# A change to a kernel

A Trainium2 kernel in raw Bass. Each change is traced through the code before it is run; then its result is given, and at the end why.

## The inputs

From the reference program:

~~~python
D_MODEL = 1024
BATCH = 1
SEQ = 256
DEPTH = 1
CHUNK = 64
Q_BLOCK = 128
MEM_LEN = 256
D_MIX = D_MODEL
MLA_HEADS = 8
MLA_NOPE = 64
MLA_ROPE = 32
MLA_V = 64
MLA_WIDTH = MLA_HEADS * MLA_V
Q_LORA = 256
KV_LORA = 128
ROPE_THETA = 10000.0
CONV_CH = D_MIX - MLA_WIDTH
CONV_WIDTH = 31
IN_COLS = Q_LORA + KV_LORA + MLA_ROPE + 2 * CONV_CH
X_HEADS = 4
X_HEAD_DIM = D_MODEL // X_HEADS
N_EXPERTS = 32
TOP_K = 4
D_FF_EXPERT = D_MODEL
SWIGLU_LIMIT = 7.0
SWIGLU_ALPHA = 1.702
MOE_BLOCK = 256
NORM_EPS = 1e-5
MAX_OFFSET = 4096
kernel_name = "hybrid_mla_conformer_memxattn_moe"
_drawn_inputs = setup_inputs
def setup_inputs(seed: int = 0) -> dict:
    key = jax.random.key(seed)
    ks = jax.random.split(key, 32)
    f32 = jnp.float32
    L = DEPTH
    def w(k, shape, fan_in):
        return jax.random.normal(k, shape, f32) * (fan_in ** -0.5)
    def gain(k, shape):
        return 1.0 + 0.02 * jax.random.normal(k, shape, f32)
    def bias(k, shape):
        return 0.01 * jax.random.normal(k, shape, f32)
    x = jax.random.normal(ks[0], (BATCH, SEQ, D_MODEL), f32)
    mem = jax.random.normal(ks[1], (BATCH, MEM_LEN, D_MODEL), f32)
    offs = jax.random.randint(ks[2], (BATCH, 1), 0, MAX_OFFSET, dtype=jnp.int32)
    positions = offs + jnp.arange(SEQ, dtype=jnp.int32)[None, :]
    return {
        "x": x,
        "mem": mem,
        "positions": positions,
        "g_mix": gain(ks[3], (L, D_MODEL)),
        "w_in": w(ks[4], (L, D_MODEL, IN_COLS), D_MODEL),
        "g_q": gain(ks[5], (L, Q_LORA)),
        "w_uq": w(ks[6], (L, Q_LORA, MLA_HEADS * (MLA_NOPE + MLA_ROPE)), Q_LORA),
        "g_kv": gain(ks[7], (L, KV_LORA)),
        "w_ukv": w(ks[8], (L, KV_LORA, MLA_HEADS * (MLA_NOPE + MLA_V)), KV_LORA),
        "w_dw": w(ks[9], (L, CONV_WIDTH, CONV_CH), CONV_WIDTH),
        "b_dw": bias(ks[10], (L, CONV_CH)),
        "g_conv_ln": gain(ks[11], (L, CONV_CH)),
        "b_conv_ln": bias(ks[12], (L, CONV_CH)),
        "w_out": w(ks[13], (L, D_MIX, D_MODEL), D_MIX),
        "g_xattn": gain(ks[14], (L, D_MODEL)),
        "g_mem": gain(ks[15], (L, D_MODEL)),
        "w_xq": w(ks[16], (L, D_MODEL, D_MODEL), D_MODEL),
        "w_xkv": w(ks[17], (L, D_MODEL, 2 * D_MODEL), D_MODEL),
        "w_xo": w(ks[18], (L, D_MODEL, D_MODEL), D_MODEL),
        "g_ffn": gain(ks[19], (L, D_MODEL)),
        "w_router": w(ks[20], (L, D_MODEL, N_EXPERTS), D_MODEL),
        "b_router": bias(ks[21], (L, N_EXPERTS)),
        "w_up": w(ks[22], (L, N_EXPERTS, D_MODEL, 2 * D_FF_EXPERT), D_MODEL),
        "b_up": bias(ks[23], (L, N_EXPERTS, 2 * D_FF_EXPERT)),
        "w_down": w(ks[24], (L, N_EXPERTS, D_FF_EXPERT, D_MODEL), D_FF_EXPERT),
        "b_down": bias(ks[25], (L, N_EXPERTS, D_MODEL)),
        "g_final": gain(ks[26], (D_MODEL,)),
    }
def setup_inputs(seed=0):
    import zlib
    import numpy as np
    out = dict(_drawn_inputs(seed))
    spreads = {}
    factors = {'g_q': 4.188,
     'g_kv': 5.365,
     'b_conv_ln': 20.251,
     'g_xattn': 24.73,
     'b_up': 34.028,
     'b_down': 39.333,
     'g_final': 7.86,
     'b_dw': 8.0,
     'g_conv_ln': 7.451,
     'g_mem': 3.831,
     'g_ffn': 3.937,
     'b_router': 7.729}
    for name, (base, spread) in spreads.items():
        noise = np.random.default_rng([zlib.crc32(name.encode()), seed]).standard_normal(out[name].shape)
        drawn = base * np.exp(spread * noise) if base else spread * noise
        out[name] = __import__('jax').numpy.asarray(drawn.astype(out[name].dtype))
    for name, factor in factors.items():
        out[name] = (out[name] * factor).astype(out[name].dtype)
    return out
~~~

## The kernel

This version passes the check below. Parts that the changes do not touch are left out, as marked.

~~~python
import numpy as np
import concourse.bass as bass
from concourse import mybir
from contextlib import ExitStack
D = 1024
T = 256
M = 256
P = 128
KT = D // P
TT = T // P
CHUNK = 64
HEADS, NOPE, ROPE, VDIM = 8, 64, 32, 64
# ... lines 13 to 17 left out
IN_COLS = TOK_COLS + 2 * CONV
# ... lines 19 to 33 left out
SLAB = 2 * D
# ... lines 35 to 37 left out
BANK = 512
PART = 256
def trunk_jobs():
    jobs = [("u0", "a", "a"), ("rx", "v", "v"), ("u1", "v", "v"), ("cv0", "a", "v")]
    jobs += [("cqT", "v", "v"), ("ckvT", "v", "v"), ("krT", "a", "a"), ("rm", "v", "v"), ("cv1", "a", "v")]
    jobs += [(f"q{t}{h}", "a", "a") for t in range(2) for h in range(2)]
    jobs += [(f"kn{i}", "a", "a") for i in range(4)]
    jobs += [(f"v{t}", "a", "a") for t in range(2)]
    jobs += [("cv2", "a", "v")]
    jobs += [(f"qT{i}", "a", "a") for i in range(4)]
    jobs += [("cv3", "a", "v")]
    jobs += [(f"s0{i}", "v", "v") for i in range(2)]
    jobs += [(f"s1{i}", "v", "v") for i in range(4)]
    jobs += [(f"xk{i}", "a", "a") for i in range(4)]
    jobs += [(f"pT0{i}", "a", "a") for i in range(2)]
    jobs += [(f"pT1{i}", "a", "a") for i in range(4)]
    jobs += [("xv0", "a", "a")]
    jobs += [(f"oT{k}", "a", "a") for k in range(4)]
# ... lines 56 to 62 stand in the diff
    jobs += [(f"xo{i}", "a", "a") for i in range(4)]
    jobs += [("wo00", "v", "v"), ("wo01", "v", "v"), ("wo10", "v", "v"), ("tT00", "v", "v"), ("tT01", "v", "v")]
    jobs += [("wo11", "v", "v"), ("lp0", "v", "v"), ("tT10", "v", "v"), ("lg0", "v", "v"), ("tT11", "v", "v"), ("wo12", "v", "v")]
    jobs += [("tT12", "v", "v"), ("lp1", "a", "a"), ("lg1", "v", "v")]
    jobs += [("rank", "v", "v"), ("count", "v", "v"), ("meta", "v", "v"), ("gT", "a", "a")]
    return jobs
# ... lines 69 to 72 left out
def build_program(nc, x, mem, positions, g_mix, w_in, g_q, w_uq, g_kv, w_ukv, w_dw, b_dw, g_conv_ln,
                  b_conv_ln, w_out, g_xattn, g_mem, w_xq, w_xkv, w_xo, g_ffn, w_router, b_router,
# ... lines 75 to 80 left out
    with ctx:
        def sb(name, cols, dt=fp32):
            return ctx.enter_context(nc.sbuf_tensor(name, [P, cols], dt))
        def sem(name):
            return ctx.enter_context(nc.semaphore(name))
        ring = sb("ring", 2 * SLABS * SLAB)
        def slab(i, n=1):
            return ring[:, i * SLAB:(i + n) * SLAB]
# ... lines 89 to 96 left out
        low, end = carve(KT * IN_COLS, [
            ("uq", 2 * HEADS * QK), ("ukv", HEADS * (NOPE + VDIM)), ("cqT", 2 * T), ("ckvT", T),
            ("krow", TT * QK), ("mask", TT * T), ("sg", 2 * T), ("trig", 2 * TT * 16)])
        assert end <= 8 * SLAB
        high, end = carve(8 * SLAB, [
# ... lines 102 to 105 left out
        assert end <= 16 * SLAB
# ... lines 107 to 109 left out
        uq_sb = part("uq").rearrange("p (k n) -> p k n", k=2)
        ukv_sb = part("ukv").rearrange("p (h n) -> p h n", h=HEADS)
# ... lines 112 to 128 left out
        rtmp = part("S1")[:, 0:4 * HEADS * 16].rearrange("p (i h j) -> p i h j", i=4, h=HEADS)
        ktmp = part("S1")[:, 512:512 + 4 * TT * 16].rearrange("p (i a j) -> p i a j", i=4, a=TT)
        ttmp = part("S0")[:, 0:8 * TT * 16].rearrange("p (i a j) -> p i a j", i=8, a=TT)
        sq4 = part("qtok")[:, 0:CT * T].rearrange("p (c t) -> p c t", c=CT)
# ... lines 133 to 138 stand in the diff
        wout_sb = slab(4, 4).rearrange("p (k n) -> p k n", k=KT)
# ... lines 140 to 145 stand in the diff
        buf_m = sb("buf_m", KT * T)
        buf_k = sb("buf_k", KT * T)
        xs = buf_x[:, :].rearrange("p (a n) -> p a n", a=TT)
# ... lines 149 to 154 stand in the diff
        mem_sb = buf_k[:, :].rearrange("p (a n) -> p a n", a=TT)
        kTm = buf_k[:, :].rearrange("p (k m) -> p k m", k=KT)
        rows = buf_k[:, :].rearrange("p (a k q) -> p a k q", a=TT, k=KT)
# ... lines 158 to 161 left out
        gfin = slab(0)[:, 0:D]
# ... lines 163 to 185 left out
        before = buf_v[:, 512:512 + P]
# ... lines 187 to 204 left out
        out_sb = slab(2).rearrange("p (a n) -> p a n", a=TT)
        squared = slab(4).rearrange("p (i n) -> p i n", i=4)
        sums, half_mean, half_less = stat[:, 12:16], stat[:, 24:26], stat[:, 26:28]
        mean_less, fin_rstd = stat[:, 28:30], stat[:, 30:32]
        def out_part(t, h):
            return out_sb[:, t, h * BANK:(h + 1) * BANK]
        def gain_part(h):
            return gfin[:, h * BANK:(h + 1) * BANK]
        def total_part(t, h):
            return acc2[t][:, h * BANK:(h + 1) * BANK]
# ... lines 215 to 221 left out
        low_banks = [ctx.enter_context(nc.psum_tensor(f"bank{i}", [P, BANK], fp32)) for i in range(4)]
        acc2 = [ctx.enter_context(nc.psum_tensor(f"total{t}", [P, D], fp32)) for t in range(TT)]
        banks = [b[:, :] for b in low_banks] + [acc2[t][:, n * BANK:(n + 1) * BANK] for t in range(TT) for n in range(2)]
# ... lines 225 to 229 left out
        for name, first, last in JOBS:
            full_at[name] = (first, 1 + sum(1 for n, f, _ in JOBS[:job_at[name]] if f == first))
            drained_at[name] = (last, 1 + sum(1 for n, _, l in JOBS[:job_at[name]] if l == last))
        NDRAIN = {s: sum(1 for j in JOBS if j[2] == s) for s in "va"}
        bank_no = [TAIL_BANKS.get(name, i % 8) for i, (name, _, _) in enumerate(JOBS)]
        a, b = job_at["w11"], job_at["h2T00"]
        bank_no[a], bank_no[b] = bank_no[b], bank_no[a]
        def bank_of(job):
            return banks[bank_no[job_at[job]]]
        def wait_full(eng, job):
            eng.wait_ge(full[full_at[job][0]], full_at[job][1])
# ... lines 241 to 247 stand in the diff
        conv_step = sem("conv_step")
        conv_pool_step = sem("conv_pool_step")
        conv_prod_ready = sem("conv_product_ready")
# ... lines 251 to 274 left out
        zsq_sum_ready = sem("conv_square_blocks_summed")
        ln_ready = sem("conv_layernorm_ready")
        lnsig_ready = sem("conv_swish_sigmoid_ready")
# ... lines 278 to 283 stand in the diff
        x2_scale = sem("x2_scale_ready")
        half_ready = sem("x2_half_mean_ready")
        rows_ready = sem("expert_rows_ready")
# ... lines 287 to 347 left out
        kp = "(k p) n -> p k n"
        up_v = w_up
        down_v = w_down
        def group(p, i):
            return slab(p * SLABS + i * GROUP, GROUP)
# ... lines 353 to 360 left out
        def _(sp):
# ... lines 362 to 380 left out
            sp.dma_start(uq_sb, w_uq[0].rearrange(kp, p=P)).then_inc(loaded["uq"], 16)
            sp.dma_start(ukv_sb, w_ukv[0].rearrange("p (h n) -> p h n", h=HEADS)).then_inc(loaded["ukv"], 16)
            load_conv(2)
            load_conv(3)
            w_xkv_v = w_xkv[0].rearrange(kp, p=P)
            for i in range(2):
                sp.dma_start(wk_sb[:, 4 * i:4 * i + 4, :], w_xkv_v[:, 4 * i:4 * i + 4, 0:D]).then_inc(loaded[f"wk{i}"], 16)
            sp.dma_start(wr3, w_router[0].rearrange(kp, p=P)).then_inc(loaded["router"], 16)
            sp.dma_start(br_sb[:, :], b_router[0:1, :].broadcast_to([P, E])).then_inc(loaded["router"], 16)
            wait_drained(sp, "cv3")
            sp.dma_start(wv_sb, w_xkv_v[:, :, D:2 * D]).then_inc(loaded["wv"], 16)
# ... lines 392 to 403 stand in the diff
                sp.dma_start(group(p, UPS + i), down_v[e, :, i * WIDE:(i + 1) * WIDE]).then_inc(slabs_in[p][UPS + i], 16)
            wait_drained(sp, "oT3")
            sp.wait_ge(yconv_ready, 1)
            for i in range(DOWNS):
                load_down(0, 0, i)
# ... lines 409 to 416 stand in the diff
            load_up(0, 0, 1)
            wait_drained(sp, "xo3")
            load_up(1, 1, 0)
# ... lines 420 to 424 left out
            for h in range(2):
                sp.dma_start(y_sb[h * 64:h * 64 + E, :], b_down[0, :, h * BANK:(h + 1) * BANK]).then_inc(loaded["bdown"], 16)
# ... lines 427 to 432 left out
            def load_slab(w, e, p, i, part, half, signal):
                lo = part * WIDE + half * SLAB
                sp.dma_start(slab(p * SLABS + i * GROUP + half), w[e, :, lo:lo + SLAB]).then_inc(signal, 16)
# ... lines 436 to 451 left out
            def load_four(w, e, p, i, part):
                lo = part * 2 * WIDE
                sp.dma_start(slab(p * SLABS + i * 4, 4), w[e, :, lo:lo + 2 * WIDE]).then_inc(slabs_in[p][2 * i], 16)
# ... lines 455 to 482 left out
            for f in range(2):
                at = (KT - 2 + f) * D
                sp.dma_start(slab(2 * SLABS - 1)[:, f * D:(f + 1) * D], down_v[E - 1, :, at:at + D]).then_inc(last_down_in[3 + f], 16)
            sp.wait_ge(up_steps, n1 * UPS + 1)
            sp.dma_start(gfin, g_final.rearrange("(a n) -> a n", a=1).broadcast_to([P, D])).then_inc(loaded["late"], 16)
# ... lines 488 to 494 left out
        def _(pool):
# ... lines 496 to 551 left out
            with pool.Fori(0, E) as e:
# ... lines 553 to 555 left out
                g.tensor_tensor(passed, cap_row, cap_row, ALU.subtract).then_inc(passed_ready, 1)
                with pool.Fori(0, pool.snap(extra + 1)) as r:
# ... lines 558 to 560 left out
                    g.tensor_tensor(cols, table[:, bass.ds(e * 4, 4)], passed, ALU.subtract).then_inc(cols_ready, 1)
# ... lines 562 to 572 left out
        def _(act):
# ... lines 574 to 579 left out
            def root(dst, src, n):
                a.activation(dst, src, ACT.Sqrt, bias=eps[:, 0:1], scale=1.0 / n).then_inc(root_ready, 1)
            def drain(job, ins):
                ins.then_inc(drained["a"], 1)
# ... lines 584 to 601 left out
            drain("u0", a.activation(u_tok[:, 0, :], bank_of("u0")[:, 0:TOK_COLS], ACT.Copy, scale=stat[:, 0:1]))
# ... lines 603 to 626 left out
            def key_job(i):
                job = f"xk{i}"
                wait_full(act, job)
                drain(job, a.activation(kTm[:, 2 * i:2 * i + 2, :].rearrange("p k m -> p (k m)"),
                                        bank_of(job)[:, :], ACT.Copy))
            def value_job(i):
# ... lines 633 to 635 left out
                drain(job, a.activation(vm[:, n, t * BANK:(t + 1) * BANK], bank_of(job)[:, :], ACT.Copy))
            wait_full(act, "krT")
            drain("krT", a.activation(KTs[NOPE:QK, :, :],
                                      bank_of("krT")[NOPE:QK, 0:T].unsqueeze(1).broadcast_to([ROPE, HEADS, T]), ACT.Copy))
            gate_job(1)
            act.wait_ge(cq_scale, 1)
            for t in range(TT):
                for h in range(2):
                    job = f"q{t}{h}"
                    wait_full(act, job)
                    drain(job, a.activation(q_tok[:, t, 4 * h:4 * h + 4, :].rearrange("p h n -> p (h n)"),
                                            bank_of(job)[:, 0:4 * QK], ACT.Copy, scale=stat[:, 4 + t:5 + t]))
            for i in range(4):
                job = f"kn{i}"
                wait_full(act, job)
                a.activation(KTs[0:NOPE, 2 * i, :], bank_of(job)[0:64, 0:T], ACT.Copy)
                drain(job, a.activation(KTs[0:NOPE, 2 * i + 1, :], bank_of(job)[64:128, 0:T], ACT.Copy))
            for t in range(TT):
                job = f"v{t}"
                wait_full(act, job)
                drain(job, a.activation(Vs[:, t, :], bank_of(job)[:, :], ACT.Copy))
            gate_job(2)
            for i in range(4):
                job = f"qT{i}"
                wait_full(act, job)
                drain(job, a.activation(qTs[0:QK, 2 * i:2 * i + 2, :].rearrange("p h t -> p (h t)"),
                                        bank_of(job)[0:QK, :], ACT.Copy))
# ... lines 663 to 669 left out
            for i in range(2):
                job = f"pT0{i}"
                wait_full(act, job)
                drain(job, a.activation(PT_early[:, 4 * i:4 * i + 4, 0:P],
                                        bank_of(job)[:, :].rearrange("p (h q) -> p h q", h=4), ACT.Copy))
            for i in range(4):
                job = f"pT1{i}"
                early, g = i < 2, i % 2
                dst = PT_early[:, 4 * g:4 * g + 4, P:T] if early else PT_late[:, 4 * g:4 * g + 4, :]
                wait_full(act, job)
                drain(job, a.activation(dst, bank_of(job)[:, :].rearrange("p (h q) -> p h q", h=4), ACT.Copy))
            value_job(0)
            for k in range(4):
                job = f"oT{k}"
                wait_full(act, job)
                drain(job, a.activation(yT[:, k, :], bank_of(job)[:, 0:T], ACT.Copy))
# ... lines 686 to 694 left out
            for t in range(TT):
                wait_drained(act, f"w{t}1")
                a.activation(slab(13)[:, t * D:(t + 1) * D], xs[:, t, :], ACT.Square,
# ... lines 698 to 708 stand in the diff
                v = px[:, t].rearrange("p h m -> p (h m)")
                a.activation(v, v, ACT.Exp, scale=stat[:, 8 + t:9 + t]).then_inc(xe_ready, 1)
            for t in range(TT):
                for g in range(2):
                    job = f"xp{t}{g}"
                    wait_full(act, job)
                    drain(job, a.activation(ptx[:, 2 * g:2 * g + 2, :, t * P:(t + 1) * P],
                                            bank_of(job)[:, :].rearrange("p (h a q) -> p h a q", h=2, a=2), ACT.Copy))
            for i in range(4):
                job = f"xo{i}"
                wait_full(act, job)
                drain(job, a.activation(oT2[:, 2 * i:2 * i + 2, :].rearrange("p k t -> p (k t)"),
                                        bank_of(job)[:, :], ACT.Copy))
# ... lines 722 to 727 left out
            for n, (lo, hi) in enumerate(((0, 6), (6, KT))):
# ... lines 729 to 731 left out
                if n == 0:
                    act.wait_ge(x2_scale, 1)
                    a.activation(rows[:, 0].rearrange("p k q -> p (k q)"), xs[:, 0, :], ACT.Copy,
# ... lines 735 to 739 left out
            drain("lp1", a.activation(partial[:, 1, :], bank_of("lp1")[:, 0:P], ACT.Copy))
            a.activation(scrap[:, 2:3], eps[:, 0:1], ACT.Exp)
            act.wait_ge(x2_scale, 2)
            a.activation(rows[:, 1].rearrange("p k q -> p (k q)"), xs[:, 1, :], ACT.Copy,
# ... lines 744 to 746 left out
            a.activation(scrap[:, 0:1], eps[:, 0:1], ACT.Copy).then_inc(y_ready, 1)
            wait_drained(act, "meta")
            def gathered(b, bank):
                act.wait_ge(g_full, b + 1)
                a.activation(G_sb, banks[bank], ACT.Copy).then_inc(g_copied, 1)
            act.wait_ge(head_full, 1)
            a.activation(G_sb[:, 0:256], banks[2][:, 0:256], ACT.Copy).then_inc(head_copied, 1)
            act.wait_ge(g_full, 1)
            a.activation(G_sb[:, 256:512], banks[1][:, 0:256], ACT.Copy).then_inc(g_copied, 1)
            wait_full(act, "gT")
            a.activation(PT2[:, :], bank_of("gT")[:, 0:T], ACT.Copy).then_inc(pt_copied, 1)
            with act.Fori(0, E - 1) as e:
                extra = act.value_load(meta_i[0:1, bass.ds(e, 1)], min_val=0, max_val=T // CAP - 1)
                first = act.value_load(meta_i[0:1, bass.ds(e + E, 1)], min_val=0, max_val=E + T * TOPK // CAP)
                with act.Fori(0, act.snap(extra + 1)) as r:
# ... lines 762 to 764 left out
                    a.activation(U_sb[:, 0:BANK], banks[0], ACT.Copy).then_inc(u_by_a, 1)
# ... lines 766 to 770 left out
                    a.activation(PT2[:, :], banks[0][:, 0:T], ACT.Copy).then_inc(pt_copied, 1)
                    gathered(b + 1, 1)
                    act.wait_ge(down_steps, b * DOWNS + DOWNS)
                    a.activation(y_sb, banks[2], ACT.Copy).then_inc(y_ready, 1)
            extra = act.value_load(meta_i[0:1, E - 1:E], min_val=0, max_val=T // CAP - 1)
            first = act.value_load(meta_i[0:1, 2 * E - 1:2 * E], min_val=0, max_val=E + T * TOPK // CAP)
            with act.Fori(0, act.snap(extra + 1)) as r:
# ... lines 778 to 782 left out
                def copied(i):
                    lo, hi = PIECES[i]
                    act.wait_ge(last_up, r * 3 + (i + 1))
                    a.activation(U_sb[:, lo * P:hi * P], banks[UP_BANKS[i]][:, 0:(hi - lo) * P], ACT.Copy).then_inc(last_u, 1)
# ... lines 787 to 790 left out
                a.activation(PT2[:, :], banks[0][:, 0:T], ACT.Copy).then_inc(pt_copied, 1)
# ... lines 792 to 796 left out
                def copied_part(h):
                    act.wait_ge(last_down, r * 2 + (h + 1))
                    a.activation(y_sb[:, h * PART:(h + 1) * PART], banks[2 + h][:, 0:PART],
                                 ACT.Copy).then_inc(last_y, 1)
# ... lines 801 to 814 left out
                for t in range(TT):
                    act.wait_ge(fin_pre, r * 2 + (t + 1))
                    act.wait_ge(fin_scale, r * 2 + (t + 1))
                    a.activation(out_part(t, 0), out_part(t, 0), ACT.Copy, scale=fin_rstd[:, t:t + 1]).then_inc(fin_a, 1)
                gathered(b + 1, 1)
        @block.vector
        def _(dve):
# ... lines 822 to 841 left out
            def free(job, ins):
                ins.then_inc(drained["v"], 1)
# ... lines 844 to 849 left out
            def on_diagonal(dst, c):
                for t in range(TT):
                    v.tensor_scalar(dst[:, t, :], ident[:, :], stat[:, c + t:c + t + 1], None, ALU.mult).then_inc(diag_ready, 1)
# ... lines 853 to 887 left out
            for i in range(4):
# ... lines 889 to 892 left out
                else:
                    free("rx", ins)
            wait_full(dve, "u1")
            free("u1", v.tensor_scalar(u_tok[:, 1, :], bank_of("u1")[:, 0:TOK_COLS], stat[:, 1:2], None, ALU.mult))
# ... lines 897 to 899 left out
            def rotate(out1, out2, x1, x2, cos, sin, tmp):
# ... lines 901 to 904 left out
                link(v.tensor_tensor(out1, tmp[0], tmp[1], ALU.subtract))
# ... lines 906 to 917 left out
            def gated(c):
                dve.wait_ge(gate_sig, c + 1)
                free(f"cv{c}", v.tensor_tensor(z[:, c, TAPS - 1:], bank_of(f"cv{c}")[:, 0:T], sg[:, c % 2, :], ALU.mult))
# ... lines 921 to 923 left out
            def conv_taps(*pieces):
                for w, c in [(w, c) for at in range(max(len(ws) for c, ws in pieces))
                             for c, ws in pieces for w in ws[at:at + 1]]:
# ... lines 927 to 937 left out
            free("cqT", v.tensor_tensor(cqT, bank_of("cqT")[:, :].rearrange("p (k t) -> p k t", k=2),
                                        bc(vecs[:, 12:14], T), ALU.mult))
            wait_full(dve, "ckvT")
            free("ckvT", v.tensor_scalar(ckvT, bank_of("ckvT")[:, 0:T], vecs[:, 14:15], None, ALU.mult))
            dve.wait_ge(loaded["memT"], 16)
            wait_full(dve, "rm")
            for k in range(KT):
                ins = v.scalar_tensor_tensor(mT[:, k, :], mT[:, k, :], gm_sb[:, k:k + 1], bank_of("rm")[:, 0:T],
                                             ALU.mult, ALU.mult)
                if k == KT - 1:
                    free("rm", ins)
# ... lines 949 to 964 left out
            for t, S, keys, per in ((0, S0, P, 4), (1, S1, T, 2)):
                for i in range(HEADS // per):
# ... lines 967 to 969 left out
                    free(job, v.tensor_tensor(S[:, per * i:per * i + per, :],
# ... lines 971 to 973 left out
                v.tensor_tensor(S, S, bc(mx, keys), ALU.subtract).then_inc(s_ready, 1)
# ... lines 975 to 985 left out
            free("mean", v.tensor_tensor(acc, acc, bank_of("mean")[:, 0:T].unsqueeze(1).broadcast_to([P, CT, T]), ALU.subtract))
# ... lines 987 to 993 left out
            free("var", v.scalar_tensor_tensor(q, bank_of("var")[:, 0:T], EPS, q, ALU.add, ALU.mult))
# ... lines 995 to 1003 left out
            def channels(jobs, t, dst, gain, parts=range(2)):
                for i in parts:
                    job = f"{jobs}{t}{i}"
                    wait_full(dve, job)
                    free(job, v.tensor_tensor(dst[:, 4 * i:4 * i + 4, t * P:(t + 1) * P],
                                              bank_of(job)[:, :].rearrange("p (k t) -> p k t", k=4),
                                              bc(gain[:, 4 * i:4 * i + 4], P), ALU.mult))
            def attention_residual(t, n):
                job = f"w{t}{n}"
# ... lines 1013 to 1027 stand in the diff
                    wait_full(dve, job)
                    bk = bank_of(job)[:, :].rearrange("p (h m) -> p h m", h=2)
                    m2 = mx[:, 2 * g:2 * g + 2]
                    link(v.tensor_reduce(m2, bk, AX.X, ALU.max))
                    free(job, v.tensor_tensor(px[:, t, 2 * g:2 * g + 2, :], bk, bc(m2, M), ALU.subtract))
# ... lines 1033 to 1039 left out
            free("xv3", v.tensor_copy(vm[:, 1, BANK:2 * BANK], bank_of("xv3")[:, :]))
# ... lines 1041 to 1050 left out
            def residual(t, n):
# ... lines 1052 to 1055 left out
                free(job, v.tensor_tensor(s, bank_of(job)[:, 0:(hi - lo) * P], s, ALU.add))
            def columns(t, i):
# ... lines 1058 to 1060 left out
                free(job, v.tensor_tensor(tT[:, lo:hi, t * P:(t + 1) * P],
# ... lines 1062 to 1072 left out
            def top_four(t):
                job = f"lg{t}"
                wait_full(dve, job)
                free(job, v.scalar_tensor_tensor(lg[:, t, :], bank_of(job)[:, 0:E], stat[:, 10 + t:11 + t],
# ... lines 1077 to 1094 left out
            free("lp0", v.tensor_copy(partial[:, 0, :], bank_of("lp0")[:, 0:P]))
            columns(1, 0)
            dve.wait_ge(loaded["router"], 32)
# ... lines 1098 to 1108 left out
            v.tensor_tensor(top4, top8[:, :, 0:TOPK], top8[:, :, 0:1].broadcast_to([P, TT, TOPK]),
                            ALU.subtract).then_inc(top_ready, 1)
# ... lines 1111 to 1114 left out
            free("rank", v.scalar_tensor_tensor(pos_v, bank_of("rank")[:, 0:2 * E].rearrange("p (a e) -> p a e", a=TT),
                                                ABSENT, pick, ALU.add, ALU.mult))
            wait_full(dve, "count")
            free("count", v.tensor_tensor(over[0:E, :], limits[0:E, :],
# ... lines 1119 to 1123 left out
            free("meta", v.tensor_tensor(meta_i[0:1, :], bank_of("meta")[0:1, 0:2 * E], e_base[0:1, :], ALU.add))
# ... lines 1125 to 1136 left out
            dve.wait_ge(loaded["bup"], 16)
# ... lines 1138 to 1160 left out
            with dve.Fori(0, E - 1) as e:
# ... lines 1162 to 1164 left out
                with dve.Fori(0, dve.snap(extra + 1)) as r:
# ... lines 1166 to 1169 left out
                    v.tensor_copy(U_sb[:, BANK:2 * BANK], banks[1]).then_inc(u_by_v, 1)
# ... lines 1171 to 1191 left out
            with dve.Fori(0, dve.snap(extra + 1)) as r:
# ... lines 1193 to 1213 left out
                dve.wait_ge(loaded["late"], 16)
# ... lines 1215 to 1236 left out
        def _(pe):
            t_ = nc.tensor
            def begin(job):
                i = job_at[job]
                same = [j for j in range(i) if bank_no[j] == bank_no[i]]
                if same:
                    wait_drained(pe, JOBS[same[-1]][0])
                return bank_of(job)
            def end(job, ins):
                ins.then_inc(full[full_at[job][0]], 1)
# ... lines 1247 to 1275 left out
            def key_job(i):
                b = begin(f"xk{i}")
                for j in range(2):
                    for k in range(KT):
                        pe.wait_ge(loaded[f"wk{k // 4}"], 16)
                        at = (2 * i + j) * P
# ... lines 1282 to 1284 left out
            def value_job(i, ks=range(KT), b=None):
                b = b if ks[0] else begin(f"xv{i}")
                a, n = divmod(i, 2)
                pe.wait_ge(loaded["wv"], 16)
# ... lines 1289 to 1297 left out
            b = begin("cqT")
# ... lines 1299 to 1301 left out
            end("cqT", ins)
            b = begin("ckvT")
# ... lines 1304 to 1306 left out
            end("ckvT", ins)
            b = begin("krT")
# ... lines 1309 to 1311 left out
            end("krT", ins)
            pe.wait_ge(diag_ready, 2 * TT)
            end("rm", t_.matmul(begin("rm")[:, 0:T], ones[:, :], part("PT1")[:, T:2 * T], start=True, stop=True))
            conv_job(1)
            wait_drained(pe, "cqT")
            pe.wait_ge(loaded["uq"], 16)
            for t in range(TT):
                for h in range(2):
                    b = begin(f"q{t}{h}")
# ... lines 1321 to 1323 left out
                    end(f"q{t}{h}", ins)
            wait_drained(pe, "ckvT")
            pe.wait_ge(loaded["ukv"], 16)
            for i in range(4):
                b = begin(f"kn{i}")
                for h in range(2):
                    ins = t_.matmul(b[h * 64:(h + 1) * 64, 0:T], ukv_sb[:, 2 * i + h, 0:NOPE], ckvT, start=True, stop=True)
                end(f"kn{i}", ins)
            for t in range(TT):
                b = begin(f"v{t}")
                end(f"v{t}", t_.matmul(b[:, :], ckvT[:, t * P:(t + 1) * P], ukv_sb[:, :, NOPE:], start=True, stop=True))
            conv_job(2)
            pe.wait_ge(q_ready, TT)
            for i in range(4):
                b = begin(f"qT{i}")
# ... lines 1339 to 1341 left out
                end(f"qT{i}", ins)
# ... lines 1343 to 1345 left out
            for i in range(2):
                b = begin(f"s0{i}")
# ... lines 1348 to 1350 left out
                end(f"s0{i}", ins)
            for i in range(4):
                b = begin(f"s1{i}")
# ... lines 1354 to 1356 left out
                end(f"s1{i}", ins)
# ... lines 1358 to 1361 left out
            for i in range(2):
                b = begin(f"pT0{i}")
                for h in range(4):
                    ins = t_.transpose(b[:, h * P:(h + 1) * P], S0[:, 4 * i + h, :], ident[:, :])
                end(f"pT0{i}", ins)
            pe.wait_ge(p_ready, 2)
            for i in range(4):
                b = begin(f"pT1{i}")
# ... lines 1370 to 1372 left out
                end(f"pT1{i}", ins)
            value_job(0)
            wait_drained(pe, "pT13")
            for k in range(4):
                b = begin(f"oT{k}")
                for h in range(2):
                    at = (2 * k + h) * VDIM
                    t_.matmul(b[h * 64:(h + 1) * 64, 0:T], Vs[:, 0, at:at + VDIM], PT_early[:, 2 * k + h, :],
                              start=True, stop=False)
                for h in range(2):
                    at = (2 * k + h) * VDIM
                    ins = t_.matmul(b[h * 64:(h + 1) * 64, P:T], Vs[:, 1, at:at + VDIM], PT_late[:, 2 * k + h, :],
                                    start=False, stop=True)
                end(f"oT{k}", ins)
            pe.wait_ge(loaded["wout"], 16)
            wb = {}
            def attention_half(t, n):
                wb[t, n] = begin(f"w{t}{n}")
                for k in range(4):
                    wait_drained(pe, f"oT{k}")
                    t_.matmul(wb[t, n][:, :], yT[:, k, t * P:(t + 1) * P], wout_sb[:, k, n * BANK:(n + 1) * BANK],
# ... lines 1394 to 1397 left out
            b = begin("mean")
            pe.wait_ge(const_ready, N_CONST)
            pe.wait_ge(conv_sum_ready, 1)
            end("mean", t_.matmul(b[:, 0:T], mean_w[:, :], block_sum, start=True, stop=True))
            attention_half(1, 1)
            begun = value_job(1, range(2))
            b = begin("var")
            pe.wait_ge(zsq_sum_ready, 1)
            end("var", t_.matmul(b[:, 0:T], mean_w[:, :], block_sum, start=True, stop=True))
# ... lines 1407 to 1409 left out
            def conv_half(t, n, ks):
                for k in ks:
                    ins = t_.matmul(wb[t, n][:, :], yT[:, k, t * P:(t + 1) * P], wout_sb[:, k, n * BANK:(n + 1) * BANK],
                                    start=False, stop=k == KT - 1)
                if ks[-1] == KT - 1:
                    end(f"w{t}{n}", ins)
            def residual_transposes(t, i):
                wait_drained(pe, f"w{t}{i}")
                b = begin(f"h2T{t}{i}")
                for k in range(4):
# ... lines 1420 to 1434 stand in the diff
            residual_transposes(0, 0)
            residual_transposes(0, 1)
# ... lines 1437 to 1462 stand in the diff
                                            start=k == 0, stop=k == 1)
                    end(f"xs{t}{g}", ins)
            value_job(3)
            for t in range(TT):
                pe.wait_ge(px_ready, t + 1)
                for g in range(2):
                    b = begin(f"xp{t}{g}")
# ... lines 1470 to 1473 left out
                    end(f"xp{t}{g}", ins)
            wait_drained(pe, "xv3")
            for i in range(4):
                wait_drained(pe, ("xp10", "xp11")[i // 2])
                b = begin(f"xo{i}")
                for j in range(2):
                    for a in range(2):
                        c = 2 * i + j
# ... lines 1482 to 1489 stand in the diff
                b = b if ks[0] else begin(f"wo{t}{n}")
                for k in ks:
                    wait_drained(pe, f"xo{k // 2}")
                    ins = t_.matmul(b[:, 0:(hi - lo) * P], oT2[:, k, t * P:(t + 1) * P], wxo_sb[:, k, lo * P:hi * P],
                                    start=k == 0, stop=k == KT - 1)
                if ks[-1] == KT - 1:
                    end(f"wo{t}{n}", ins)
                return b
            def columns(t, i):
                wait_drained(pe, f"wo{t}{i}")
                b = begin(f"tT{t}{i}")
# ... lines 1501 to 1503 left out
                end(f"tT{t}{i}", ins)
            def partial_logits(t, ks=range(KT), b=None):
                b = b if ks[0] else begin(f"lp{t}")
                for k in ks:
# ... lines 1508 to 1510 left out
                if ks[-1] == KT - 1:
                    end(f"lp{t}", ins)
                return b
            def logits(t):
                b = begin(f"lg{t}")
                pe.wait_ge(router_set, N_ROUTER)
                end(f"lg{t}", t_.matmul(b[:, 0:E], partial[:, t, :], fold, start=True, stop=True))
            def residual_into_total(t, n):
                t_.matmul(banks[4 + 2 * t + n], ident[:, :], xs[:, t, n * BANK:(n + 1) * BANK], start=True, stop=False)
# ... lines 1520 to 1535 left out
            rank, count = begin("rank"), begin("count")
# ... lines 1537 to 1546 left out
            end("rank", t_.matmul(rank[:, E:2 * E], before[:, :], pick[:, 1, :], start=False, stop=True))
            end("count", t_.matmul(count[0:E, 0:1], pick[:, 1, :], ones[:, 0:1], start=False, stop=True))
            b = begin("meta")
# ... lines 1550 to 1552 left out
            end("meta", ins)
# ... lines 1554 to 1560 left out
            def columns_of_half(half, bank, signal):
                for c in range(2):
                    at = (2 * half + c) * P
                    ins = t_.transpose(banks[bank][:, c * P:(c + 1) * P], G_sb[:, at:at + P], ident[:, :])
# ... lines 1565 to 1609 left out
            b = begin("gT")
            pe.wait_ge(gates_ready, 1)
            t_.transpose(b[:, 0:P], gates2[:, 0, :], ident[:, :]).then_inc(pt_full, 1)
            end("gT", t_.transpose(b[:, P:T], gates2[:, 1, :], ident[:, :]))
            def up_products(w, bank, c0, c1, k, first, last):
# ... lines 1615 to 1646 left out
            def add_last_y(at, n):
                pe.wait_ge(y_ready, n + 1)
                pe.wait_ge(pt_copied, n + 1)
                if at == 0:
                    pe.wait_ge(loaded["bdown"], 32)
                combine()
            def expert(e, at, turns=0, rounds=None):
                p = at % 2
                extra, first = rounds or rounds_of(e)
                def wait_in(i):
                    if i in starts(at):
                        pe.wait_ge(slabs_in[p][i], transfers_into(at, i) * 16 + turns * 16)
# ... lines 1659 to 1705 left out
            def last_expert(p):
# ... lines 1707 to 1710 left out
                with pe.Fori(0, pe.snap(extra + 1)) as r:
# ... lines 1712 to 1745 left out
                    def last_down_rows(part, fs):
                        for f in fs:
# ... lines 1748 to 1751 left out
                            for h in range(2):
                                at = (part * KT + f) * BANK + h * PART
# ... lines 1754 to 1802 left out
~~~

## The check

Each version is built for the chip and then run in the instruction-level simulator with its race detector on. The run must end, and the outputs must be finite and agree with the reference within bounds. A version can fail by a data race, a semaphore race, a deadlock, NaN or inf, wrong values, a read of memory that it has not written, or a refusal by the build. The simulator fills memory that was never written with NaN and refuses most reads of bytes that still belong to an earlier tile.

## Change 1, to the kernel above

~~~diff
--- before.py
+++ after.py
@@ -56,7 +56,7 @@
     jobs += [("mean", "v", "v"), ("var", "a", "v"), ("xv1", "a", "a"), ("xv2", "a", "a")]
     jobs += [("w00", "v", "v"), ("w01", "v", "v"), ("w10", "v", "v"), ("h2T00", "v", "v"), ("h2T01", "v", "v")]
     jobs += [("h2T10", "v", "v"), ("w11", "v", "v"), ("h2T11", "v", "v")]
-    jobs += [(f"xq{i}", "a", "a") for i in range(4)]
+    jobs += [("xq0", "a", "a")] + [(f"xq{i}", "v", "v") for i in range(1, 7)]
     jobs += [(f"xs{t}{g}", "v", "v") for t in range(2) for g in range(2)]
     jobs += [("xv3", "v", "v")]
     jobs += [(f"xp{t}{g}", "a", "a") for t in range(2) for g in range(2)]
@@ -133,6 +133,7 @@
         rstd_t = part("u")[:, 0:T]
         block_sum = part("u")[:, T:2 * T]
         qT2 = slab(12).rearrange("p (k t) -> p k t", k=KT)
+        q_block = {(t, n): qT2[:, 4 * n:4 * n + 4, t * P:(t + 1) * P] for t in range(2) for n in range(2)}
         px = slab(13).rearrange("p (a h m) -> p a h m", a=TT, h=XH)
         ptx = slab(14).rearrange("p (h a q) -> p h a q", h=XH, a=M // P)
         wk_sb = slab(16, 4).rearrange("p (k n) -> p k n", k=KT)
@@ -140,6 +141,11 @@
         wv_sb = slab(0, 4).rearrange("p (k n) -> p k n", k=KT)
         wxq_sb = slab(16, 4).rearrange("p (k n) -> p k n", k=KT)
         wxo_sb = slab(18, 4).rearrange("p (k n) -> p k n", k=KT)
+        wq_block = {(i, n): wxq_sb[:, 4 * i:4 * i + 4, n * BANK:(n + 1) * BANK] for i in range(2) for n in range(2)}
+        wq_t1, wq_t2 = (slab(20 + i).rearrange("p (k n) -> p k n", k=4) for i in range(2))
+        wq_t3, wq_t4 = wq_block[0, 1], wq_block[0, 0]
+        q_s1, q_s2, q_s3, q_s4 = (slab(14)[:, i * BANK:(i + 1) * BANK].rearrange("p (k t) -> p k t", k=4) for i in range(4))
+        q_p1, q_u2 = (slab(15)[:, i * BANK:(i + 1) * BANK].rearrange("p (k t) -> p k t", k=4) for i in range(2))
         buf_v = slab(22)
         buf_x = slab(23)
         buf_f = sb("buf_f", KT * T)
@@ -149,6 +155,7 @@
         hT = buf_f[:, :].rearrange("p (k t) -> p k t", k=KT)
         yT = hT
         h2T = hT
+        h2_block = {(t, i): h2T[:, 4 * i:4 * i + 4, t * P:(t + 1) * P] for t in range(2) for i in range(2)}
         tT = hT
         mT = buf_m[:, :].rearrange("p (k t) -> p k t", k=KT)
         oT2 = mT
@@ -241,7 +248,7 @@
         def wait_drained(eng, job):
             eng.wait_ge(drained[drained_at[job][0]], drained_at[job][1])
         names = ["x0", "x1", "mem", "memT", "pos", "by_channel", "xT0", "xT1", "xT2", "xT3", "xT4", "wu0", "wu1", "wu2", "wu3", "wu4",
-                 "wc0", "wc1", "wc2", "wc3", "uq", "ukv", "wk0", "wk1", "wv", "wout", "wxq0", "wxq1", "wxo0", "wxo1", "bdown", "router", "bup", "late"]
+                 "wc0", "wc1", "wc2", "wc3", "uq", "ukv", "wk0", "wk1", "wv", "wout", "wxq", "wxo", "bdown", "router", "bup", "late"]
         loaded = {n: sem(f"loaded_{n}") for n in names}
         const_ready = sem("const_ready")
         v_chain = sem("vector_step")
@@ -278,6 +285,8 @@
         yconv_ready = sem("conv_output_ready")
         x1_squares = sem("x1_squares_summed")
         x1_scale = sem("x1_scale_ready")
+        wq_sums = sem("query_weight_sums_ready")
+        h2_sums = sem("query_input_sums_ready")
         xe_ready = sem("cross_exp_ready")
         px_ready = sem("cross_probs_ready")
         x2_squares = sem("x2_squares_summed")
@@ -392,12 +401,10 @@
             sp.dma_start(bup_sb[:, :], b_up).then_inc(loaded["bup"], 16)
             wait_drained(sp, "s13")
             sp.dma_start(wout_sb, w_out[0].rearrange(kp, p=P)).then_inc(loaded["wout"], 16)
-            w_xo_v = w_xo[0].rearrange(kp, p=P)
-            sp.dma_start(wxo_sb[:, 4:8, :], w_xo_v[:, 4:8, :]).then_inc(loaded["wxo1"], 16)
             wait_drained(sp, "xk3")
             w_xq_v = w_xq[0].rearrange(kp, p=P)
             for i in range(2):
-                sp.dma_start(wxq_sb[:, 4 * i:4 * i + 4, :], w_xq_v[:, 4 * i:4 * i + 4, :]).then_inc(loaded[f"wxq{i}"], 16)
+                sp.dma_start(wxq_sb[:, 4 * i:4 * i + 4, :], w_xq_v[:, 4 * i:4 * i + 4, :]).then_inc(loaded["wxq"], 16)
             def load_up(e, p, i):
                 sp.dma_start(group(p, i), up_v[e, :, i * WIDE:(i + 1) * WIDE]).then_inc(slabs_in[p][i], 16)
             def load_down(e, p, i):
@@ -409,8 +416,11 @@
             wait_drained(sp, "w11")
             load_up(0, 0, 2)
             load_up(0, 0, 3)
-            wait_drained(sp, "xq3")
-            sp.dma_start(wxo_sb[:, 0:4, :], w_xo_v[:, 0:4, :]).then_inc(loaded["wxo0"], 16)
+            w_xo_v = w_xo[0].rearrange(kp, p=P)
+            wait_full(sp, "xq4")
+            sp.dma_start(wxo_sb[:, 4:8, :], w_xo_v[:, 4:8, :]).then_inc(loaded["wxo"], 16)
+            wait_full(sp, "xq6")
+            sp.dma_start(wxo_sb[:, 0:4, :], w_xo_v[:, 0:4, :]).then_inc(loaded["wxo"], 16)
             load_up(1, 1, 2)
             wait_drained(sp, "xv3")
             load_up(0, 0, 0)
@@ -698,11 +708,8 @@
                              accum_out=stat[:, 8 + t:9 + t]).then_inc(x1_squares, 1)
             act.wait_ge(x1_squares, TT)
             root(roots[:, 8:10], stat[:, 8:10], D)
-            for i in range(4):
-                job = f"xq{i}"
-                wait_full(act, job)
-                drain(job, a.activation(qT2[:, 2 * i:2 * i + 2, :].rearrange("p k t -> p (k t)"),
-                                        bank_of(job)[:, :], ACT.Copy))
+            wait_full(act, "xq0")
+            drain("xq0", a.activation(q_p1.rearrange("p k t -> p (k t)"), bank_of("xq0")[:, :], ACT.Copy))
             act.wait_ge(x1_scale, 1)
             for t in range(TT):
                 wait_drained(act, f"xs{t}1")
@@ -1013,15 +1020,49 @@
                 wait_full(dve, job)
                 s = xs[:, t, n * BANK:(n + 1) * BANK]
                 free(job, v.tensor_tensor(s, bank_of(job)[:, :], s, ALU.add))
+            def weight_sum(dst, x, y, n):
+                v.tensor_tensor(dst, x, y, ALU.subtract).then_inc(wq_sums, 1)
+                dve.wait_ge(wq_sums, n)
+            def input_sum(dst, x, y, op, n):
+                v.tensor_tensor(dst, x, y, op).then_inc(h2_sums, 1)
+                dve.wait_ge(h2_sums, n)
+            def query_sum(job, dst, other, last=True):
+                wait_full(dve, job)
+                ins = v.tensor_tensor(dst, other, bank_of(job)[:, :].rearrange("p (k t) -> p k t", k=4), ALU.add)
+                if last:
+                    free(job, ins)
+            dve.wait_ge(loaded["wxq"], 32)
+            weight_sum(wq_t1, wq_block[0, 1], wq_block[0, 0], 1)
+            weight_sum(wq_t2, wq_block[1, 1], wq_t1, 2)
             attention_residual(0, 0)
+            weight_sum(wq_t3, wq_block[1, 1], wq_block[0, 1], 3)
             attention_residual(0, 1)
             attention_residual(1, 0)
             channels("h2T", 0, h2T, gx_sb)
             channels("h2T", 1, h2T, gx_sb, range(1))
+            wait_drained(dve, "h2T10")
+            input_sum(q_s3, h2_block[0, 0], h2_block[1, 0], ALU.subtract, 1)
             attention_residual(1, 1)
             channels("h2T", 1, h2T, gx_sb, range(1, 2))
+            wait_drained(dve, "h2T11")
+            input_sum(q_s1, h2_block[1, 0], h2_block[1, 1], ALU.add, 2)
+            input_sum(q_s2, q_s1, h2_block[0, 0], ALU.subtract, 3)
+            input_sum(q_s4, h2_block[0, 1], q_s2, ALU.subtract, 4)
+            wait_full(dve, "xq0")
+            weight_sum(wq_t4, wq_block[1, 0], wq_t2, 4)
+            wait_drained(dve, "xq0")
+            query_sum("xq1", q_block[0, 0], q_p1)
+            query_sum("xq2", q_u2, q_p1)
+            wait_drained(dve, "xq2")
+            query_sum("xq3", q_block[1, 0], q_u2)
+            wait_drained(dve, "xq3")
+            query_sum("xq4", q_block[1, 1], q_block[1, 0], last=False)
+            query_sum("xq4", q_block[0, 1], q_u2)
+            wait_drained(dve, "xq4")
             rstd("x1", 8, D)
             v.tensor_scalar(stat[:, 8:10], stat[:, 8:10], float(XD) ** -0.5, None, ALU.mult).then_inc(x1_scale, 1)
+            query_sum("xq5", q_block[1, 0], q_block[1, 0])
+            query_sum("xq6", q_block[0, 1], q_block[0, 1])
             for t in range(TT):
                 for g in range(2):
                     job = f"xs{t}{g}"
@@ -1420,15 +1461,13 @@
                     at = (4 * i + k) * P
                     ins = t_.transpose(b[:, k * P:(k + 1) * P], xs[:, t, at:at + P], ident[:, :])
                 end(f"h2T{t}{i}", ins)
-            def query_part(b, i, j, ks):
-                wait_drained(pe, f"h2T1{ks[0] // 4}")
-                for k in ks:
-                    pe.wait_ge(loaded[f"wxq{k // 4}"], 16)
-                    at = (2 * i + j) * P
-                    ins = t_.matmul(b[:, j * T:(j + 1) * T], wxq_sb[:, k, at:at + P], h2T[:, k, :],
-                                    start=k == 0, stop=k == KT - 1)
-                if j == 1 and ks[-1] == KT - 1:
-                    end(f"xq{i}", ins)
+            def query_product(job, w, h):
+                b = begin(job)
+                for j in range(4):
+                    for k in range(4):
+                        ins = t_.matmul(b[:, j * P:(j + 1) * P], w[:, k, j * P:(j + 1) * P], h[:, k, :],
+                                        start=k == 0, stop=k == 3)
+                end(job, ins)
             conv_half(0, 0, range(4, KT))
             conv_half(0, 1, range(4, KT))
             conv_half(1, 0, range(4, KT))
@@ -1437,26 +1476,27 @@
             conv_half(1, 1, range(4, 6))
             residual_transposes(1, 0)
             conv_half(1, 1, range(6, KT))
-            qb = [begin(f"xq{i}") for i in range(2)]
-            query_part(qb[0], 0, 0, range(4))
+            wait_drained(pe, "h2T00")
+            pe.wait_ge(loaded["wxq"], 32)
+            query_product("xq0", wq_block[0, 0], h2_block[0, 0])
             residual_transposes(1, 1)
-            query_part(qb[1], 1, 0, range(4))
-            query_part(qb[0], 0, 0, range(4, KT))
-            query_part(qb[0], 0, 1, range(4))
-            query_part(qb[0], 0, 1, range(4, KT))
-            query_part(qb[1], 1, 0, range(4, KT))
-            query_part(qb[1], 1, 1, range(4))
-            query_part(qb[1], 1, 1, range(4, KT))
-            for i in range(2, 4):
-                b = begin(f"xq{i}")
-                for j in range(2):
-                    query_part(b, i, j, range(4))
-                    query_part(b, i, j, range(4, KT))
+            wait_drained(pe, "h2T01")
+            query_product("xq1", wq_block[1, 0], h2_block[0, 1])
+            pe.wait_ge(h2_sums, 3)
+            pe.wait_ge(wq_sums, 3)
+            query_product("xq2", wq_t2, q_s2)
+            query_product("xq3", wq_t3, q_s3)
+            query_product("xq4", wq_t1, q_s1)
+            wait_drained(pe, "h2T11")
+            pe.wait_ge(wq_sums, 4)
+            query_product("xq5", wq_t4, h2_block[1, 1])
+            pe.wait_ge(h2_sums, 4)
+            query_product("xq6", wq_block[1, 1], q_s4)
             for t in range(TT):
                 for g in range(2):
                     b = begin(f"xs{t}{g}")
+                    wait_drained(pe, ("xq1", "xq6", "xq5", "xq4")[2 * t + g])
                     for h in range(2):
-                        wait_drained(pe, f"xq{2 * g + h}")
                         for k in range(2):
                             c = 2 * (2 * g + h) + k
                             ins = t_.matmul(b[:, h * M:(h + 1) * M], qT2[:, c, t * P:(t + 1) * P], kTm[:, c, :],
@@ -1482,8 +1522,7 @@
                         ins = t_.matmul(b[:, j * T:(j + 1) * T], vm[:, a, c * P:(c + 1) * P], ptx[:, c // 2, a, :],
                                         start=a == 0, stop=a == 1)
                 end(f"xo{i}", ins)
-            for i in range(2):
-                pe.wait_ge(loaded[f"wxo{i}"], 16)
+            pe.wait_ge(loaded["wxo"], 32)
             pe.wait_ge(loaded["router"], 32)
             def output_job(t, n, ks=range(KT), b=None):
                 lo, hi = OUTPUT_PARTS[t, n]
~~~

### Trace

1. The hunks, in order.
- `trunk_jobs`: `xq0..xq3` (ACT) become `xq0` on "a" and `xq1..xq6` on "v".
- Names: `q_block` over slab 12; `wq_block`; `wq_t1`, `wq_t2` in slabs 20 and 21; `wq_t3`, `wq_t4` over `wq_block[0,1]`, `wq_block[0,0]`; `q_s1..q_s4` in slab 14; `q_p1`, `q_u2` in slab 15; `h2_block`.
- Semaphores: `wxq0/1` and `wxo0/1` merge into `wxq` and `wxo`; `wq_sums` and `h2_sums` are new.
- SP: both `wxo` loads move late, behind `wait_full(sp, "xq4")` and `wait_full(sp, "xq6")`.
- ACT: one drain, `xq0` into `q_p1`.
- DVE: weight sums, input sums, query sums.
- PE: seven `query_product` calls; the `xs` waits are remapped; one wait of 32 on `wxo`.

2. Is the algebra right? With h as left factor, A(t,i)=`h2_block[t,i]` and B(i,n)=`wq_block[i,n]`. s1=A10+A11, s2=s1-A00, s3=A00-A10, s4=A01-s2. t1=B01-B00, t2=B11-t1, t3=B11-B01, t4=B10-t2.
Products: xq0=A00·B00, xq1=A01·B10, xq2=s2·t2, xq3=s3·t3, xq4=s1·t1, xq5=A11·t4, xq6=s4·B11.
Results: q00=xq0+xq1; u2=xq0+xq2; q10=u2+xq3+xq5; q11=u2+xq3+xq4; q01=u2+xq4+xq6. These are the Winograd formulas, with t4 negated and therefore added. Values are right.

3. Are the matmuls legal? `query_product` runs j=0..3, each with k=0..3 and `start=k == 0`, into a 128-column piece of one bank of 512. A later `start` clears the bits of the whole bank, but group j is finished before group j+1 starts, and the Trainium skill says bits are cleared, not data. Closed. Each `query_sum` has one PSUM input and one SBUF input, which VectorE allows.

4. Bank reuse. Number w00=0, w01=1, w10=2, h2T00=3, h2T01=4, h2T10=5, w11=6, h2T11=7, xq0=8 up to xq6=14, relative to one base. Banks repeat every 8, and w11 and h2T00 swap. `begin` then waits: xq0 on w00, xq1 on w01, xq2 on w10, xq3 on w11, xq4 on h2T01, xq5 on h2T10, xq6 on h2T00. `TAIL_BANKS` is left out, but a tail override does not suggest itself for these names. All those drains come before the query sums on DVE, so there is no cycle here.

5. Counts. PE ends xq0 ("a"), then h2T11, xq1..xq6 ("v"), matching the list's order per stream. DVE frees w11, h2T11, xq1..xq6 in list order; xq4 is freed once, by the second call. Sums: `wq_sums` 1..4 and `h2_sums` 1..4 are incremented by DVE alone, each followed by its own wait. `wxq` and `wxo` each get two loads, and the waits are for the full 32. Closed.

6. Deadlock? DVE first needs `wxq` at 32; SP issues it after `wait_drained(sp, "xk3")`, an ACT drain ahead of this section. PE's xq0 needs h2T00, which DVE frees before its `wait_full(dve, "xq0")`; h2T11 needs w11, freed earlier too. xq2 needs `h2_sums` 3 and `wq_sums` 3, both before DVE waits on xq0. xq5 needs `wq_sums` 4, which needs only xq0. No cycle.

7. Overwrites in slabs 16 and 17. t3 replaces `wq_block[0,1]` after t1 has been read from it and awaited; PE never uses the original. t4 replaces `wq_block[0,0]` after `wait_full(dve, "xq0")`, so PE's read is finished. Both closed.

8. The late `wxo` loads. `wxo_sb = slab(18, 4)`, two k rows per slab: rows 0 to 3 are slabs 18 and 19, rows 4 to 7 are slabs 20 and 21. So the load `wxo_sb[:, 4:8, :]` writes over `wq_t1` (slab 20) and `wq_t2` (slab 21). Is every reader of those done at `wait_full(sp, "xq4")`?
PE readers: xq2 reads t2, xq4 reads t1. Matmuls complete in program order, so full xq4 covers both.
DVE readers: `weight_sum(wq_t2, wq_block[1, 1], wq_t1, 2)` reads t1, and PE waited for `wq_sums` 3 before xq2, so it is covered. `weight_sum(wq_t4, wq_block[1, 0], wq_t2, 4)` reads t2. Is that covered?

9. Chain for the fourth sum. DVE order: `input_sum(q_s2, ..., 3)`, `input_sum(q_s4, ..., 4)`, `wait_full(dve, "xq0")`, then the sum that reads `wq_t2`. PE order: `pe.wait_ge(h2_sums, 3)`, `pe.wait_ge(wq_sums, 3)`, xq2, xq3, xq4, and only afterwards `pe.wait_ge(wq_sums, 4)`. Everything PE waits on up to the end of xq4 (h2_sums 3, wq_sums 3, drains of w10, w11, h2T01) happens on DVE before that sum. Could SP have another wait? Before the load it has `wait_drained(sp, "w11")` and `wait_full(sp, "xq4")`; w11 is also earlier on DVE. Thus nothing makes the load of slab 21 follow DVE's read of `wq_t2`. PE could finish xq4 with DVE still on q_s4 or t4; the three products make it likely that DVE is earlier in time, but no semaphore says so. The read and the DMA write are unordered.

10. The second load, rows 0 to 3, hits slabs 18 and 19, which hold `wq_block[1,*]`. DVE's last read there is the same t4 sum, and PE waits `wq_sums` 4 before xq5; xq6 is the last PE read. `wait_full(sp, "xq6")` covers both. The contrast with step 9 is exactly the wait on 4. `load_up(1, 1, 2)` follows the same wait.

11. Other buffers. `q_s*` in slab 14 are last read by xq6; `ptx` is written there only after xp jobs, which follow on PE. `q_u2` is drained at xq2 and awaited before its reads. The first xq4 sum reads q10 after `wait_drained(dve, "xq3")`; xq5 and xq6 update in place after `wait_drained(dve, "xq4")`. The `xs` tuple gives (0,0) xq1, (0,1) xq6, (1,0) xq5, (1,1) xq4, the final writers of those four blocks. The carve of earlier tenants in slabs 14 and 15 is left out; nothing further can be concluded there.

12. Forecast. Algebra, counts, banks and progress hold. The one fault is the DMA write of `wxo_sb[:, 4:8, :]` into slab 21 against DVE's read of `wq_t2` for `wq_t4`: `wait_full(sp, "xq4")` speaks for PE and for what PE had waited for, and PE meets `wq_sums` 4 after xq4. A race detector that judges by ordering should report it as a data race, even if timing usually leaves values right. The remaining doubt is whether the detector reports it when the accesses do not overlap in time.

Verdict before the run: it fails with a data race (chance of passing: 14 in 100).

### Result

The version failed with a data race.

~~~text
RaceCondition: Single-core race (core 0)
WRITE(ring) without proper synchronization with prior op READ(ring) which is DVE instruction #228, but this WRITE is only synchronized with DVE instructions through #226. The current op is SDMA packets on HWDGE queue of SP (qSPDynamicHW) engines 0,1,2,3,4,5,6,7,8,9,10,11,12,13,14,15 (#29 on engine 0).
Prior Instruction I-1705 : DVE TensorTensor wait:S[psum_full_for_scalar]>=39 out=[dt.float32@ring_set+32768:[[49152, 128], [1024, 4], [1, 512]]] in=[dt.float32@ring_set+36864:[[49152, 128], [1024, 4], [1, 512]], dt.float32@ring_set+43008:[[49152, 128], [1, 2048]]] op=AluOpType.subtract  update:S[query_weight_sums_ready]++1
Current Instruction I-88 :  SP DMACopy wait:S[psum_full_for_vector]>=24 out=[dt.float32@ring_set+40960:[[49152, 128], [1024, 4], [1, 1024]]] in=[dt.float32@in_w_xo_dram_set+524288:[[1024, 128], [131072, 4], [1, 1024]]] queue=qSPDynamicHW mode=Copy oob_is_err=True cce_op=AluOpType.bypass single_packet=False ant_dge_precooked=True  update:S[loaded_wxo]+=16
~~~

## Trying a fix

Step 9 found this fault. DVE #228 waits for `xq0` (39) and reads `wq_t2` at 43008, slab 21; SP's write from 40960 covers slabs 20 and 21. Its wait for `xq4` (24) reaches DVE #226 only. The first `wxo` load must also wait for the fourth `wq_sums` increment.

~~~diff
--- before.py
+++ after.py
@@ -419,4 +419,5 @@
             w_xo_v = w_xo[0].rearrange(kp, p=P)
             wait_full(sp, "xq4")
+            sp.wait_ge(wq_sums, 4)
             sp.dma_start(wxo_sb[:, 4:8, :], w_xo_v[:, 4:8, :]).then_inc(loaded["wxo"], 16)
             wait_full(sp, "xq6")
~~~

The fourth increment comes from the completed DVE subtraction, so the load now follows the last DVE read of `wq_t2`, while the kept wait for `xq4` covers the PE reads of `wq_t1` and `wq_t2`. DVE reaches that sum with nothing needed from the `wxo` loads, so no cycle appears. `wq_sums` ends at 4, so the count is reachable. The remaining risk is a hidden fault in the left-out tenants of slabs 14 and 15. Chance of passing: 87 in 100.

The patched version passed the check.

The pass confirms that the reported race is gone and that no second fault shows in the simulator; the patched version was not run on a chip. The patch cures the fault: SP's wait is met when the `wq_t4` subtraction completes. It gives up only the chance to issue the load of rows 4 to 7 before that sum. "Must also wait" is too strong: `pe.wait_ge(wq_sums, 4)` moved ahead of xq4 would also order the load. No other printed place needs mending.

## Why change 1 failed

A DMA write that SP issues into a buffer needs a wait that covers every earlier read of its bytes by a compute engine, on each engine that reads. The rule comes from the message, and the Trainium skill's overview page calls unsynced concurrent access to the same memory a real hazard. Before the change slabs 20 and 21 held no query scratch, so this load had no such read to follow. A chip is exposed too: DVE could read `w_xo` data and compute a wrong `wq_t4` from it, if it had not finished that read when the load's writes landed after the three products (not run).

The trace in hindsight. The verdict before the run was right, for the reported cause. Steps 8 and 9 decided it, and they hold. Step 4 rested partly on a guess, since `TAIL_BANKS` is left out, and step 11 left the earlier tenants of slabs 14 and 15 open. The patched version, which adds one wait only, passes, so for the check neither hides a fault, and the algebra and progress hold. The message settles the doubt of step 12: the detector judged by ordering.

To carry over. When scratch is placed in a buffer that a later DMA refills, list every reader on every engine and check that the DMA's wait covers the last one; a wait on a PE product covers a DVE read only if what PE had waited for before the product implies that the read is finished, as it does before `xq5` and `xq6` and not before `xq4`.
